# A change to a kernel

A Trainium2 kernel in raw Bass. Each change is traced through the code before it is run; then its result is given, and at the end why.

## The inputs

From the reference program:

~~~python
D_MODEL = 1024
BATCH = 1
SEQ = 256
DEPTH = 1
ATT_HEADS = 8
ATT_HEAD_DIM = 64
ATT_WIDTH = ATT_HEADS * ATT_HEAD_DIM
MOBA_BLOCK = 256
MOBA_TOPK = 3
MOBA_QBLOCK = 16
ROPE_THETA = 10000.0
HGRN_HEADS = 4
HGRN_KEY_DIM = 128
HGRN_VAL_DIM = 128
HGRN_FDIM = HGRN_HEADS * HGRN_KEY_DIM
HGRN_VDIM = HGRN_HEADS * HGRN_VAL_DIM
HGRN_CHUNK = 64
N_EXPERTS = 32
TOP_K = 4
D_EXPERT = 1024
SWIGLU_LIMIT = 7.0
SWIGLU_ALPHA = 1.702
MOE_BLOCK = 128
RMS_EPS = 1e-6
NEG = -1e30
IN_WIDTHS = [ATT_WIDTH, ATT_WIDTH, ATT_WIDTH,
             HGRN_FDIM, HGRN_FDIM, HGRN_VDIM, HGRN_VDIM,
             D_MODEL, D_MODEL]
D_IN = sum(IN_WIDTHS)
IN_SPLITS = list(np.cumsum(IN_WIDTHS)[:-1].tolist())
kernel_name = 'hybrid_moba_hgrn2_moe_block'
_drawn_inputs = setup_inputs
def setup_inputs(seed: int = 0) -> dict:
    key = jax.random.key(seed)
    ks = jax.random.split(key, 16)
    f32 = jnp.float32
    nrm = lambda k, shape, s: jax.random.normal(k, shape, f32) * s
    return {
        'x': jax.random.normal(ks[0], (BATCH, SEQ, D_MODEL), f32),
        'norm1_w': 1.0 + nrm(ks[1], (DEPTH, D_MODEL), 0.02),
        'w_in': nrm(ks[2], (DEPTH, D_MODEL, D_IN), D_MODEL ** -0.5),
        'moba_up': nrm(ks[3], (DEPTH, ATT_WIDTH, D_MODEL), ATT_WIDTH ** -0.5),
        'hgrn_lb_logits': nrm(ks[4], (DEPTH + 1, HGRN_FDIM), 0.1),
        'hgrn_norm_w': 1.0 + nrm(ks[5], (DEPTH, HGRN_VDIM), 0.02),
        'hgrn_up': nrm(ks[6], (DEPTH, HGRN_VDIM, D_MODEL), HGRN_VDIM ** -0.5),
        'w_out': nrm(ks[7], (DEPTH, D_MODEL, D_MODEL), D_MODEL ** -0.5),
        'norm2_w': 1.0 + nrm(ks[8], (DEPTH, D_MODEL), 0.02),
        'router_w': nrm(ks[9], (DEPTH, D_MODEL, N_EXPERTS), D_MODEL ** -0.5),
        'router_b': nrm(ks[10], (DEPTH, N_EXPERTS), 0.01),
        'w_gate_up': nrm(ks[11], (DEPTH, N_EXPERTS, D_MODEL, 2 * D_EXPERT), D_MODEL ** -0.5),
        'b_gate_up': nrm(ks[12], (DEPTH, N_EXPERTS, 2 * D_EXPERT), 0.01),
        'w_down': nrm(ks[13], (DEPTH, N_EXPERTS, D_EXPERT, D_MODEL), D_EXPERT ** -0.5),
        'b_down': nrm(ks[14], (DEPTH, N_EXPERTS, D_MODEL), 0.01),
        'final_norm_w': 1.0 + nrm(ks[15], (D_MODEL,), 0.02),
    }
def setup_inputs(seed=0):
    import zlib
    import numpy as np
    out = dict(_drawn_inputs(seed))
    spreads = {}
    factors = {'hgrn_lb_logits': 3.13,
     'hgrn_norm_w': 2.697,
     'b_gate_up': 8.0,
     'b_down': 8.0,
     'final_norm_w': 2.867}
    for name, (base, spread) in spreads.items():
        noise = np.random.default_rng([zlib.crc32(name.encode()), seed]).standard_normal(out[name].shape)
        drawn = base * np.exp(spread * noise) if base else spread * noise
        out[name] = __import__('jax').numpy.asarray(drawn.astype(out[name].dtype))
    for name, factor in factors.items():
        out[name] = (out[name] * factor).astype(out[name].dtype)
    return out
~~~

## The kernel

This version passes the check below. Parts that the changes do not touch are left out, as marked.

~~~python
import concourse.bass as bass
from concourse import mybir
from contextlib import ExitStack
F32 = mybir.dt.float32
F32R = mybir.dt.float32r
I32 = mybir.dt.int32
ALU = mybir.AluOpType
ACT = mybir.ActivationFunctionType
AX = mybir.AxisListType
P = 128
T = 256
TT = T // P
# ... lines 13 to 17 left out
E = 32
# ... lines 19 to 27 left out
PAIRS = E // 2
# ... lines 29 to 47 left out
AT_PIECE = {(p[0], p[1]): n for n, p in enumerate(PIECES)}
# ... lines 49 to 84 left out
class Steps:
    def __init__(self, eng, own):
        self.eng, self.own, self.count, self.last = eng, own, {}, None
    def did(self, ins, sem=None, by=1):
        sem = self.own if sem is None else sem
# ... lines 90 to 92 left out
        self.last = (sem, self.count[key])
    def settle(self):
        self.eng.wait_ge(*self.last)
def hybrid_block(nc, A, out):
    ctx = ExitStack()
    with ctx:
        def sb(name, shape, dt=F32):
            return ctx.enter_context(nc.sbuf_tensor(name, shape, dt))
        def sem(name):
            return ctx.enter_context(nc.semaphore(name))
# ... lines 103 to 141 left out
        X = sb("X", [P, TT, D])
        CST = sb("CST", [P, 256])
# ... lines 144 to 148 left out
        ident = CST[:, 0:128]
        iota = CST[:, 128:128 + CAP]
        rowtab = CST[:, 192:192 + 2 * E].rearrange("p (g e) -> p g e", g=2)
# ... lines 152 to 192 left out
        RB = EARLY[:, 432:432 + E]
        bias_raw = mpage(7)
        DN_B = mpage(1)[0:E, :]
# ... lines 196 to 208 left out
        wT = SELT[0:E, :]
# ... lines 210 to 216 left out
        def half_rows(tt, half):
            return rows_of(tt)[:, 512 * half:512 * half + 512].rearrange("p (k q) -> p q k", k=4)
# ... lines 219 to 251 left out
        PS = [ctx.enter_context(nc.psum_tensor(f"PS{b}", [P, 512], F32)) for b in range(BANKS)]
        acc = [[PS[2 * t + n] for n in range(2)] for t in range(TT)]
        gu = [PS[4], PS[5]]
        gath, multi = PS[6], PS[7]
        def bank(name):
            return PS[BANK_OF[AT_UNIT[name]]]
        def turned_mix(j):
            return bank(f"mT{j}")[:].rearrange("p (k t) -> p k t", k=4)
        x_loaded = [sem(f"x_loaded{tt}") for tt in range(TT)]
        small_loaded, lmask_loaded, n2w_loaded = sem("small_loaded"), sem("lmask_loaded"), sem("n2w_loaded")
        w_loaded = [sem(f"w_loaded{s}") for s in range(RING)]
        router_ready = sem("router_ready")
        moe_small_loaded, bias_loaded, fw_loaded = sem("moe_small_loaded"), sem("bias_loaded"), sem("fw_loaded")
        bias_hi_ready, bias_ready, pick_ready = sem("bias_hi_ready"), sem("bias_ready"), sem("pick_ready")
        bank_filled = sem("bank_filled")
        drained_by = {"act": sem("drained_by_act"), "dve": sem("drained_by_dve")}
        act_step, dve_step, pool_step = sem("act_step"), sem("dve_step"), sem("pool_step")
        pool_ready, at_moved, at_ready = sem("pool_ready"), sem("at_moved"), sem("at_ready")
        eps_ready, root_ready, xn_ready = sem("eps_ready"), sem("root_ready"), sem("xn_ready")
        f_ready, logf_ready, sgq_ready = sem("f_ready"), sem("logf_ready"), sem("sgq_ready")
        dec_in_ready, dec_ready = sem("dec_in_ready"), sem("dec_ready")
        lb_in_ready, lb_ready = sem("lb_in_ready"), sem("lb_ready")
        diff_ready, decay_ready, kq_ready, kx_ready, qk_ready = (
            sem(n) for n in ("diff_ready", "decay_ready", "kq_ready", "kx_ready", "qk_ready"))
        q_roped, k_roped = sem("q_roped"), sem("k_roped")
        dx_ready, dx_exp, mix_step = sem("dx_ready"), sem("dx_exp"), sem("mix_step")
        round_moved, fin_step = sem("round_moved"), sem("fin_step")
        smax_ready, exp_ready, prob_ready = sem("smax_ready"), sem("exp_ready"), sem("prob_ready")
        osq_ready, rms_ready, sig_ready, yb_ready = (
            sem(n) for n in ("osq_ready", "rms_ready", "sig_ready", "yb_ready"))
        root2_ready, rstd2_ready, xn2_ready = sem("root2_ready"), sem("rstd2_ready"), sem("xn2_ready")
        first_sel_ready, x_regrouped = sem("first_sel_ready"), sem("x_regrouped")
        lgmax_ready, lgexp_ready, mask_ready, wts_ready, rounds_ready = (
            sem(n) for n in ("lgmax_ready", "lgexp_ready", "mask_ready", "wts_ready", "rounds_ready"))
        root3_ready, rstd_ready, out_ready, out_stored, last_y_ready = (
            sem(n) for n in ("root3_ready", "rstd_ready", "out_ready", "out_stored", "last_y_ready"))
        squared, pool_scaled = sem("squared"), sem("pool_scaled")
        ident_loaded = sem("ident_loaded")
        hi_ready, lo_ready = sem("hi_ready"), {"dve": sem("lo_ready_dve"), "pool": sem("lo_ready_pool")}
        hT_hi_ready, hT_lo_ready = sem("hT_hi_ready"), sem("hT_lo_ready")
# ... lines 292 to 298 stand in the diff
        part_loaded = [sem(f"part_loaded{n}") for n in range(3)]
        weights_used = sem("weights_used")
        selw_ready = sem("selw_ready")
        sel_ready, selT_filled, selT_drained = sem("sel_ready"), sem("selT_filled"), sem("selT_drained")
        gath_filled, hTe_ready = sem("gath_filled"), sem("hTe_ready")
        gu_filled, gu_drained = sem("gu_filled"), sem("gu_drained")
        gate_ready, sigm_ready, act_ready = sem("gate_ready"), sem("sigm_ready"), sem("act_ready")
        up_ready = sem("up_ready")
        actT_filled, actT_ready = sem("actT_filled"), sem("actT_ready")
        y_filled, y_ready, moe_done = sem("y_filled"), sem("y_ready"), sem("moe_done")
        def filled(eng, name):
            eng.wait_ge(bank_filled, AT_UNIT[name] + 1)
        def wait_drained(eng, name):
            who, n = drained(name)
            eng.wait_ge(drained_by[who], n)
        wi = A["w_in"].rearrange("l (k p) n -> p (l k) n", p=P)
        load_src = {"mu": A["moba_up"].rearrange("l (k p) n -> p (l k) n", p=P),
                    "hu": A["hgrn_up"].rearrange("l (k p) n -> p (l k) n", p=P)}
        wo = A["w_out"].rearrange("l (k p) n -> p (l k) n", p=P)
        load_src["wo0"], load_src["wo1"] = wo[:, :, 0:512], wo[:, :, 512:1024]
        for g in range(11):
            load_src[g] = wi[:, :, g * GROUP:(g + 1) * GROUP]
        last_unit = {FB: "f1", QB: "q1", QA: "qa1", KA: "ka1", VA: "va1", IB: "ib1", GB: "g1", GA0: "ga1",
                     GA1: "ga3", GB0: "gb1", GB1: "gb3", "mu": "mu3", "hu": "hu3", "wo0": "wo10", "wo1": "wo11"}
        wgu = A["w_gate_up"].rearrange("l e (u p k) n -> (l e) u p (k n)", p=P, k=4)
        wdn = A["w_down"].rearrange("l e (p c) n -> (l e) p (c n)", p=P)
        gu_slot = [slots(n).rearrange("p (k n) -> p k n", k=2) for n in range(SLOTS)]
        dn_slot = [slots(n).rearrange("p (k n) -> p k n", k=4) for n in range(SLOTS)]
        def ring(j, m):
            return m
        def by_slots(j, m, first_round):
            return not first_round or j < 2 or j == PAIRS - 1
        def odd_loads(m, first_round, pairs=PAIRS):
            return sum(1 for j in range(pairs) if by_slots(j, m - 1, first_round))
        def unit_src(e, m):
            src = wgu[e + m // 4, m % 4 // 2] if m < 8 else wdn[e + (m - 8) // 2]
# ... lines 335 to 344 left out
        def _(sp):
# ... lines 346 to 352 left out
            for n, what in enumerate(LOADS):
# ... lines 354 to 359 left out
                if what == "wo0":
                    filled(sp, "ya1")
                    for x in range(4):
                        sp.dma_start(bias_raw[E * x:E * x + E, :],
# ... lines 364 to 410 left out
                    sp.wait_ge(weights_used, p * 8 + (m - m // 4 if m < 8 else 6 + (m - 8) // 2) + 1)
            def load_pair(p, e, j, first_round, stop=12):
                for m in range(0, stop, 2):
                    if by_slots(j, m, first_round):
                        for n in (m, m + 1):
                            if first_round and j == 1 and n == 0:
                                sp.wait_ge(first_half_used, 1)
                                sp.dma_start(slots(0)[:, 0:2048], slot_src(e, 0)[:, 0:2048]).then_inc(first_half_loaded, 16)
                                used(0, 0)
                                sp.dma_start(slots(0)[:, 2048:], slot_src(e, 0)[:, 2048:4096]).then_inc(slot_loaded[0], 16)
                                continue
                            used(p + (n - SLOTS) // 12, (n - SLOTS) % 12)
                            load(e, j, n)
                    else:
                        for n in (m, m + 1):
                            used(p + (n - SLOTS) // 12, (n - SLOTS) % 12)
                        load_unit(e, j, m)
            last = PAIRS - 1
            for j in range(1, last):
                load_pair(j, 2 * j, j, True)
            load_pair(last, E - 2, last, True, stop=10)
            parts = [(10, 0, 2, slot_loaded[10]), (10, 2, 4, part_loaded[0]),
                     (11, 0, 2, slot_loaded[11]), (11, 2, 3, part_loaded[1]), (11, 3, 4, part_loaded[2])]
            for m, c0, c1, done in parts:
                if c0 == 0:
                    used(last + (m - SLOTS) // 12, (m - SLOTS) % 12)
                sp.dma_start(slots(ring(last, m))[:, 1024 * c0:1024 * c1],
                             slot_src(E - 2, m)[:, 1024 * c0:1024 * c1]).then_inc(done, 16)
            sp.wait_ge(rounds_ready, 1)
            most = sp.value_load(CMI[0:1, 0:1], min_val=0, max_val=T)
            with sp.If(most > CAP):
                with sp.Fori(1, ROUNDS) as r:
                    with sp.If(most > r * CAP):
                        for m in range(12):
                            used(r * PAIRS - 1, m)
                            load(0, 0, m)
                        for j in range(1, PAIRS):
                            load_pair(r * PAIRS + j, 2 * j, j, False)
            sp.wait_ge(x_free, 1)
            sp.dma_start(FW, A["final_norm_w"].unsqueeze(0).to_broadcast([P, D])).then_inc(fw_loaded, 16)
            for (tt, half), ready in (((0, 0), (out_ready, 1)), ((0, 1), (pool_scaled, 1)), ((1, 1), (out_ready, 2))):
                c = slice(512 * half, 512 * half + 512)
                sp.wait_ge(*ready)
                sp.dma_start(out[0, tt * P:(tt + 1) * P, c], OUT[:, tt, c]).then_inc(out_stored, 16)
            sp.wait_ge(out_stored, 16 * 2 * TT)
        @block.gpsimd
        def _(pool):
            st = Steps(pool, pool_step)
            st.did(nc.gpsimd.memset(reset, 1.0))
            st.settle()
            nc.gpsimd.memset(reset.rearrange("p (c t) -> p c t", t=CHUNK)[:, :, 0:1], 0.0).then_inc(pool_ready, 1)
            nc.gpsimd.memset(page(14), 0.0).then_inc(pool_ready, 1)
            pool.wait_ge(cst_loaded, 48)
            for raw, units, done in ((qraw, "qa", q_roped), (kraw, "ka", k_roped)):
                for tt in range(TT):
                    wait_drained(pool, f"{units}{tt}")
                    r4 = raw[:, 512 * tt:512 * tt + 512].rearrange("p (h f c) -> p h f c", h=HEADS, f=2)
                    t1 = rt1[:, 512 * tt:512 * tt + 512].rearrange("p (h f c) -> p h f c", h=HEADS, f=2)
                    t2 = rt2[:, 512 * tt:512 * tt + 512].rearrange("p (h f c) -> p h f c", h=HEADS, f=2)
                    cs = rcos[:, tt, :].unsqueeze(1).to_broadcast([P, HEADS, 32])
                    sn = rsin[:, tt, :].unsqueeze(1).to_broadcast([P, HEADS, 32])
                    st.settle()
                    for f in range(2):
                        nc.gpsimd.tensor_tensor(t1[:, :, f, :], r4[:, :, f, :], cs, ALU.mult)
                        ins = nc.gpsimd.tensor_tensor(t2[:, :, f, :], r4[:, :, 1 - f, :], sn, ALU.mult)
                    st.did(ins)
                    st.settle()
                    nc.gpsimd.tensor_tensor(r4[:, :, 0, :], t1[:, :, 0, :], t2[:, :, 0, :], ALU.subtract)
                    st.did(nc.gpsimd.tensor_tensor(r4[:, :, 1, :], t1[:, :, 1, :], t2[:, :, 1, :], ALU.add), done)
            pool.wait_ge(k_roped, TT)
            pool.wait_ge(at_moved, 1)
            nc.gpsimd.memset(AT[CHUNK:P, :, 0, :], 0.0).then_inc(at_ready, 1)
            def regroup(to, x):
                for half in range(2):
                    c = slice(512 * half, 512 * half + 512)
                    ins = nc.gpsimd.tensor_copy(to[:, c].rearrange("p (k q) -> p q k", k=4),
                                                x[:, c].rearrange("p (q k) -> p q k", k=4))
                return ins
# ... lines 489 to 498 left out
        def _(se):
# ... lines 500 to 639 left out
            for dst, src in ((RW.rearrange("p (u k) e -> p u k e", k=4), A["router_w"].rearrange("l (u p k) e -> p (l u) k e", p=P, k=4)),
                             (RB, A["router_b"].to_broadcast([P, E]))):
# ... lines 642 to 706 left out
            def pair(p, last=False):
                expert(p * 2, 0)
                se.wait_ge(selT_filled, p + 1)
                nc.scalar.copy(selT, gath[:, 0:T]).then_inc(selT_drained, 1)
                expert(p * 2 + 1, 1)
                drain_y(p * 2, 0)
                if last:
                    se.wait_ge(y_filled, p * 2 + 2)
                    nc.scalar.copy(Y[64:128, 0:512], gu[0][0:64, :]).then_inc(y_ready, 1)
                else:
                    drain_y(p * 2 + 1, 1)
            se.wait_ge(rounds_ready, 1)
            most = se.value_load(CMI[0:1, 0:1], min_val=0, max_val=T)
            with se.Fori(0, E // 2 - 1) as p:
                pair(p)
            pair(E // 2 - 1, last=True)
            with se.If(most > CAP):
                with se.Fori(1, ROUNDS) as r:
                    with se.If(most > r * CAP):
                        with se.Fori(0, E // 2) as p:
                            pair(r * (E // 2) + p)
            nc.scalar.activation(ssb[:, 0:1], eps, ACT.Sqrt)
            done = st.count[act_step.name]
            for tt in range(TT):
                for n in range(2):
                    se.wait_ge(moe_done, 2 * tt + n + 1)
                    nc.scalar.activation(out_junk, acc[tt][n][:], ACT.Square,
# ... lines 734 to 747 left out
        def _(ve):
# ... lines 749 to 781 left out
            st.did(v.tensor_scalar(lbm, lbd, 1.0, None, ALU.add))
# ... lines 783 to 785 left out
            st.did(v.tensor_scalar(oml, lb, -1.0, 1.0, ALU.mult, ALU.add))
# ... lines 787 to 791 left out
            for h in range(GH):
                c = slice(T * h, T * h + T)
                st.did(v.tensor_scalar(bcum[:, c], kf[:, c], oml[:, h:h + 1], lb[:, h:h + 1], ALU.mult, ALU.add), f_ready if h == GH - 1 else None)
            st.settle()
            st.did(v.tensor_scalar(kf[:], bcum[:], -1.0, 1.0, ALU.mult, ALU.add))
# ... lines 797 to 805 left out
            st.did(v.tensor_tensor_scan(bcum[:], reset, logf[:], 0.0, ALU.mult, ALU.add), dec_in_ready)
# ... lines 807 to 887 left out
            def softmax_max(h):
# ... lines 889 to 892 left out
                drain(f"sc{h}", v.tensor_tensor(s, bank(f"sc{h}")[:, 0:384], amask, ALU.add))
# ... lines 894 to 946 left out
            def mix(j):
# ... lines 948 to 951 left out
                st.did(v.tensor_tensor(ga[:, c], ga[:, c], gb[:, c], ALU.add), mix_step)
# ... lines 953 to 966 left out
            st.did(v.tensor_tensor(bias_parts[2 * E:4 * E], bias_raw[2 * E:4 * E], bias_parts[2 * E:4 * E], ALU.subtract),
                   bias_ready)
            mixed_lo(3)
            def residual(tt, n):
                name = f"wo{tt}{n}"
                filled(ve, name)
                xs = half_rows(tt, n)
                drain(name, v.tensor_tensor(xs, bank(name)[:].rearrange("p (q k) -> p q k", k=4), xs, ALU.add))
# ... lines 975 to 977 left out
            def highest(tt):
# ... lines 979 to 983 left out
                drain(f"lg{tt}", v.scalar_tensor_tensor(out=lt, in0=bank(f"lg{tt}")[:, 0:E], scalar=rstd[:, tt:tt + 1], in1=RB,
                                                        op0=ALU.mult, op1=ALU.add))
# ... lines 986 to 988 left out
            def chosen(tt):
                lt, g, q = lg[:, tt, :], gt[:, tt, :], eq[:, tt, :]
                v4 = top8[:, tt, TOPK - 1:TOPK].to_broadcast([P, E])
# ... lines 992 to 995 left out
                st.did(v.tensor_tensor_scan(mask[:, tt, :], q, q, 0.0, ALU.add, ALU.bypass))
                st.settle()
                st.did(v.tensor_scalar(need[:, tt:tt + 1], cgt[:, tt:tt + 1], -1.0, float(TOPK), ALU.mult, ALU.add))
# ... lines 999 to 1002 left out
                st.did(v.tensor_tensor(mask[:, tt, :], g, q, ALU.add), mask_ready)
            def first_places(tt):
                filled(ve, f"pos{tt}")
                st.settle()
                drain(f"pos{tt}", v.scalar_tensor_tensor(out=posm[:, tt, :], in0=bank(f"pos{tt}")[:, 0:E], scalar=1.0,
                                                         in1=mask[:, tt, :], op0=ALU.add, op1=ALU.mult))
# ... lines 1009 to 1017 left out
            st.did(v.tensor_tensor(RW, RW, n2w.unsqueeze(2).to_broadcast([P, KD, E]), ALU.mult), router_ready)
# ... lines 1019 to 1033 left out
                    for f in range(2):
                        ins = v.tensor_scalar(sel[:, tt, CAP * f:CAP * f + CAP], iota[:, 0:CAP],
                                              posm[:, tt, bass.ds(e + f, 1)], rstd[:, tt:tt + 1],
                                              ALU.is_equal, ALU.mult)
                ins.then_inc(sel_ready, 1)
            def select_weighted(e):
                for tt in range(TT):
                    for f in range(2):
                        ins = v.tensor_scalar(selw[:, tt, CAP * f:CAP * f + CAP], iota[:, 0:CAP],
                                              posm[:, tt, bass.ds(e + f, 1)], wts[:, tt, bass.ds(e + f, 1)],
                                              ALU.is_equal, ALU.mult)
                ins.then_inc(selw_ready, 1)
            def bias_selector(e):
                rows = rowtab[:, :, bass.ds(e, 2)].unsqueeze(3).to_broadcast([P, 2, 2, CAP])
                return v.tensor_copy(pick.rearrange("p f g s -> p g f s"), rows)
            def drain_gathered(p):
                for part, src in enumerate((gath, multi if isinstance(p, int) and p == 0 else gu[0])):
                    ve.wait_ge(gath_filled, p * 2 + part + 1)
                    v.tensor_tensor(hTe[:, 4 * part:4 * part + 4, :], src[:].rearrange("p (k s) -> p k s", k=4),
                                    n2w[:, 4 * part:4 * part + 4].unsqueeze(2).to_broadcast([P, 4, P]),
                                    ALU.mult).then_inc(hTe_ready, 1)
            def activate(i, b, half):
                ve.wait_ge(gu_filled, i * 2 + half + 1)
                g2 = gu[half][:].rearrange("p (n f) -> p n f", f=2)
                v.tensor_scalar(gate[b], g2[:, :, 0], LIMIT, None, ALU.min).then_inc(gate_ready, 1)
                if half:
                    ve.wait_ge(act_ready, i * 2 + 1)
                v.tensor_scalar(up[b], g2[:, :, 1], LIMIT, -LIMIT, ALU.min, ALU.max).then_inc(gu_drained, 1)
                ve.wait_ge(gu_drained, i * 2 + half + 3)
                v.scalar_tensor_tensor(out=up[b], in0=up[b], scalar=1.0, in1=gate[b],
                                       op0=ALU.add, op1=ALU.mult).then_inc(up_ready, 1)
                ve.wait_ge(up_ready, i * 2 + half + 1)
                ve.wait_ge(sigm_ready, i * 2 + half + 1)
                v.tensor_tensor(act[b].rearrange("p (c q) -> p q c", c=8)[:, 32 * half:32 * half + 32, :],
                                up[b].rearrange("p (q c) -> p q c", c=8), sg.rearrange("p (q c) -> p q c", c=8),
                                ALU.mult).then_inc(act_ready, 1)
# ... lines 1070 to 1076 stand in the diff
                if not last:
                    select_weighted(e)
# ... lines 1079 to 1084 stand in the diff
                if not last:
                    bias_selector(e + 2)
                    drain_gathered(p + 1)
            st.did(v.tensor_copy(marks[:, 1:2], eps), gu_drained)
            st.did(v.tensor_copy(marks[:, 2:3], eps), gu_drained)
            drain_gathered(0)
            st.did(bias_selector(0), pick_ready)
            ve.wait_ge(lgexp_ready, TT)
            st.did(v.tensor_tensor(cum, cum, mask, ALU.mult))
            st.settle()
            st.did(v.reduce_sum(wsum, cum, AX.X))
            st.settle()
            st.did(v.reciprocal(wrec, wsum))
            st.settle()
            st.did(v.tensor_tensor(wts, cum, wrec.unsqueeze(2).to_broadcast([P, TT, E]), ALU.mult), wts_ready)
            filled(ve, "all")
            drain("all", v.reduce_max(CM, bank("all")[:, 0:E], AX.X))
            st.settle()
            st.did(v.tensor_copy(CMI[0:1, 0:1], CM[0:1, 0:1]), rounds_ready)
            filled(ve, "wT")
            drain("wT", v.tensor_copy(wT, bank("wT")[0:E, 0:T]))
            st.settle()
# ... lines 1107 to 1113 stand in the diff
                with ve.Fori(1, ROUNDS) as r:
                    with ve.If(most > r * CAP):
                        v.tensor_scalar(posm, posm, -float(CAP), None, ALU.add).then_inc(round_moved, 1)
                        bias_selector(0)
                        ve.wait_ge(round_moved, r)
                        select(0)
                        drain_gathered(r * (E // 2))
                        with ve.Fori(0, E // 2 - 1) as p:
                            pair(r * (E // 2) + p, p * 2)
                        pair(r * (E // 2) + (E // 2 - 1), E - 2, last=True)
            f = Steps(ve, fin_step)
            def weigh(tt, n):
                ve.wait_ge(squared, 2 * tt + n + 1)
                c = slice(512 * n, 512 * n + 512)
                f.did(v.tensor_tensor(OUT[:, tt, c], acc[tt][n][:], FW[:, c], ALU.mult))
            def inverse_root(tt):
                ve.wait_ge(root3_ready, tt + 1)
                f.did(v.reciprocal(rstd[:, tt:tt + 1], rroot[:, tt:tt + 1]), rstd_ready)
                f.settle()
            ve.wait_ge(fw_loaded, 16)
            weigh(0, 0)
            weigh(0, 1)
            inverse_root(0)
            f.did(v.tensor_scalar(OUT[:, 0, 0:512], OUT[:, 0, 0:512], rstd[:, 0:1], None, ALU.mult), out_ready)
            weigh(1, 0)
            inverse_root(1)
            f.did(v.scalar_tensor_tensor(out=OUT[:, 1, 512:1024], in0=acc[1][1][:], scalar=rstd[:, 1:2], in1=FW[:, 512:1024],
                                         op0=ALU.mult, op1=ALU.mult), out_ready)
        @block.tensor
        def _(pe):
            mm, tr = nc.tensor.matmul, nc.tensor.transpose
            n_unit = [0]
            def claim(name):
                for user in BANK_USER[name]:
                    wait_drained(pe, user)
                return bank(name)
# ... lines 1150 to 1163 left out
            def transposed(name, tt, j):
                ps = begin(name)
                for a in range(4):
                    k = 4 * j + a
                    ins = tr(ps[:, P * a:P * a + P], XN[:, tt, P * k:P * k + P], ident)
# ... lines 1169 to 1171 left out
            end(tr(begin("rows")[:, 0:20], ROWS[0:20, :], ident[0:20, 0:20]))
# ... lines 1173 to 1177 left out
            for tt in range(TT):
                for j in range(2):
                    wait_drained(pe, f"xT{tt}{j}")
                for a in range(2):
                    for k in range(KD):
                        ins = mm(ps[:, T * a + P * tt:T * a + P * tt + P], w[:, k, P * a:P * a + P],
# ... lines 1184 to 1188 left out
            def split_T(name, what, j):
# ... lines 1190 to 1193 left out
                for a in range(2):
                    for w, x in ((w_h, hT_hi), (w_l, hT_hi), (w_h, hT_lo)):
# ... lines 1196 to 1199 left out
                        for k in range(KD):
                            ins = mm(ps[:, T * a:T * a + T], w[:, k, P * a:P * a + P], x[:, k, :],
                                     start=(k == 0 and w is w_h and x is hT_hi), stop=(k == KD - 1 and x is hT_lo))
                end(ins)
            def split(name, what, tt, hi=hT_hi, lo=hT_lo, lo_there=(hT_lo_ready, 1), kn=KD, half=0):
                ps = begin(name)
                last = AT_PIECE[what, 2 * half + 1]
                s, (buf, _) = LOADS.index(what) % RING, PIECES[last][3]
# ... lines 1208 to 1210 left out
                pe.wait_ge(hi_ready, last + 1)
                for k in range(kn):
                    mm(ps[:].rearrange("p (j n) -> p j n", j=2), hi[:, k, rows], w_h[:, k, 2 * half:2 * half + 2],
                       start=(k == 0), stop=False)
                wait_lo(what, 2 * half + 1)
                for k in range(kn):
                    mm(ps[:], hi[:, k, rows], w_l[:, k], start=False, stop=False)
                pe.wait_ge(*lo_there)
                for k in range(kn):
                    ins = mm(ps[:].rearrange("p (j n) -> p j n", j=2), lo[:, k, rows], w_h[:, k, 2 * half:2 * half + 2],
# ... lines 1221 to 1225 left out
            def level(name):
# ... lines 1227 to 1238 left out
                for h in range(GH):
                    if name == "X":
                        ins = mm(ps[:, P * h:P * h + P], lhs[:, h, 0:P], rhs[:, h, P:T], start=True, stop=True)
                    elif name == "L6":
                        for b in range(2):
                            c = C * (GH * b + h)
                            ins = mm(ps[0:C, c:c + C], lhs[:, h, P * b:P * b + C],
                                     rhs[:, h, P * b + C:P * b + P], start=True, stop=True)
                    else:
                        for b in range(2):
                            for o in (0, C):
                                c = slice(P * b + o, P * b + o + C)
                                ins = mm(ps[o:o + C, C * (GH * b + h):C * (GH * b + h) + C], lhs[:, h, c], rhs[:, h, c],
                                         start=True, stop=True)
                end(ins)
            def turned(raw, u):
                for j in range(2):
                    ps = begin(f"{u}{j}")
                    for a in range(2):
                        for tt in range(TT):
                            c = 512 * tt + P * (2 * j + a)
                            ins = tr(ps[:, T * a + P * tt:T * a + P * tt + P], raw[:, c:c + P], ident)
                    end(ins)
            def scores(h):
                both = begin(f"sc{h}"), bank(f"sc{h + 1}")
                claim(f"sc{h + 1}")
                for c, q, k in ((0, 0, 0), (128, 1, 1), (256, 1, 0)):
                    for f, ps in enumerate(both):
                        r = slice(64 * f, 64 * f + 64)
                        ins = mm(ps[:, c:c + P], qT[r, h // 2, P * q:P * q + P], kT[r, h // 2, P * k:P * k + P],
# ... lines 1269 to 1273 left out
            def probs_T(h):
                ps = begin(f"pT{h}")
                pe.wait_ge(prob_ready, h + 1)
                for a in range(3):
                    ins = tr(ps[:, P * a:P * a + P], SM[:, h % 4, P * a:P * a + P], ident)
                end(ins)
            def recurrent_out(j):
                ps = begin(f"o{j}")
                for a in range(2):
                    h, o = 2 * j + a, T * a
                    c = slice(P * h, P * h + P)
                    for b in range(2):
                        ins = mm(ps[:, o + P * b:o + P * b + P], ib[:, b, c],
                                 AT[:, GH * b + h].rearrange("p f t -> p (f t)"), start=True, stop=(b == 0))
                    ins = mm(ps[:, o + P:o + T], ib[:, 0, c], CT[:, h, :], start=False, stop=True)
# ... lines 1289 to 1326 left out
            for j in range(2):
                ps = begin(f"ms{j}")
                pe.wait_ge(osq_ready, j + 1)
                end(mm(ps[:], ones, sq[:, 512 * j:512 * j + 512], start=True, stop=True))
# ... lines 1331 to 1334 left out
            for j in range(2):
                ps = begin(f"ya{j}")
                for a in range(2):
                    for q, k, c in ((0, 0, 0), (1, 1, 128), (1, 0, 256)):
                        for f in range(2):
                            h = 4 * j + 2 * a + f
                            ins = mm(ps[64 * f:64 * f + 64, T * a + P * q:T * a + P * q + P],
# ... lines 1342 to 1347 left out
            def turn_mix(j):
                ps = begin(f"mT{j}")
                pe.wait_ge(mix_step, j + 1)
                for a in range(4):
                    c = unit_cols(j).start + P * a
                    ins = tr(ps[:, P * a:P * a + P], ga[:, c:c + P], ident)
# ... lines 1354 to 1361 left out
            def mixed():
# ... lines 1363 to 1365 left out
                def high_and_rest(tt, kh):
                    pe.wait_ge(mix_hi_ready, 2 * kh + tt + 1)
                    ks = range(4 * kh, 4 * kh + 4)
                    for k in ks:
                        mm(ps[tt][:], mix_hi[:, k, P * tt:P * tt + P], w_h[:, k], start=(k == 0), stop=False)
                    wait_lo("wo0", kh)
                    for k in ks:
                        mm(ps[tt][:], mix_hi[:, k, P * tt:P * tt + P], w_l[:, k], start=False, stop=False)
                def low(tt, kh):
                    wait_drained(pe, f"mT{2 * kh + tt}")
                    for k in range(4):
                        ins = mm(ps[tt][:], mix_lo[kh][:, k, P * tt:P * tt + P], w_h[:, 4 * kh + k],
# ... lines 1378 to 1391 left out
            def keep_clock(free_bank, cols):
                mm(free_bank[:, 0:cols], ident, rows_of(0)[:, 0:cols], start=True, stop=True)
            w1_h = hi_b.rearrange("p (k n) -> p k n", k=KD)
            w1_l = w_lo[LOADS.index("wo1") % RING].rearrange("p (k n) -> p k n", k=KD)
            def high1(ps, tt, kh):
                pe.wait_ge(hi_ready, AT_PIECE["wo1", kh] + 1)
                for k in range(4 * kh, 4 * kh + 4):
                    mm(ps[:], mix_hi[:, k, P * tt:P * tt + P], w1_h[:, k], start=(k == 0), stop=False)
            def rest1(ps, tt, kh):
                wait_lo("wo1", kh)
                for k in range(4 * kh, 4 * kh + 4):
                    mm(ps[:], mix_hi[:, k, P * tt:P * tt + P], w1_l[:, k], start=False, stop=False)
            def low1(ps, tt, kh):
                for k in range(4 * kh, 4 * kh + 4):
                    ins = mm(ps[:], mix_lo[kh][:, k - 4 * kh, P * tt:P * tt + P], w1_h[:, k], start=False, stop=(k == KD - 1))
                return ins
            def turned_x1(tt, half):
                ps = claim(f"x1T{tt}{half}")
                wait_drained(pe, f"wo{tt}{half}")
                for a in range(4):
                    c = 512 * half + P * a
                    ins = tr(ps[:, P * a:P * a + P], rows_of(tt)[:, c:c + P], ident)
                end(ins, f"x1T{tt}{half}")
            def logits(tt, half):
                ps = claim(f"lg{tt}") if half == 0 else bank(f"lg{tt}")
                wait_drained(pe, f"x1T{tt}{half}")
                for k in range(4 * half, 4 * half + 4):
                    ins = mm(ps[:, 0:E], HT[:, k, P * tt:P * tt + P], RW[:, k, :], start=(k == 0), stop=(k == KD - 1))
                if half:
                    end(ins, f"lg{tt}")
            def places(tt):
                ps = claim(f"pos{tt}")
                if tt:
                    mm(ps[:, 0:E], ones, mask[:, 0, :], start=True, stop=False)
                pe.wait_ge(mask_ready, tt + 1)
                end(mm(ps[:, 0:E], ucum, mask[:, tt, :], start=(tt == 0), stop=True), f"pos{tt}")
            def hidden(tt, k):
                return rows_of(tt)[:, P * k:P * k + P]
            def first_gather(tt, part):
                for a in range(4):
                    ins = mm((multi if part else gath)[:, P * a:P * a + P], hidden(tt, 4 * part + a), sel[:, tt, :],
                             start=(tt == 0 and a == 0), stop=(tt == 1), skip_group_check=True)
# ... lines 1434 to 1469 left out
            def gather(p):
                pe.wait_ge(sel_ready, p + 1)
                for part, dst in enumerate((gath, gu[0])):
                    for a in range(4):
                        for tt in range(TT):
                            ins = mm(dst[:, P * a:P * a + P], hidden(tt, 4 * part + a), sel[:, tt, :],
                                     start=(tt == 0), stop=(tt == TT - 1))
                    ins.then_inc(gath_filled, 1)
            def totals():
                ps = bank("all")
                for tt in range(TT):
                    ins = mm(ps[:, 0:E], ones, mask[:, tt, :], start=(tt == 0), stop=(tt == TT - 1))
# ... lines 1482 to 1484 left out
                for tt in range(TT):
                    ins = tr(ps[0:E, P * tt:P * tt + P], wts[:, tt, 0:E], ident)
                end(ins, "wT")
            def combine(tiles=range(TT)):
                for tt in tiles:
                    for n in range(2):
                        ins = mm(acc[tt][n][:], selT[:, P * tt:P * tt + P], Y[:, 512 * n:512 * n + 512],
                                 start=False, stop=True, skip_group_check=True)
                return ins
            def arrived(at, m):
# ... lines 1495 to 1500 left out
                if m % 2 == 0:
                    pe.wait_ge(slot_loaded[m], 16 * (j + 1) if isinstance(r, int) else r * (16 * PAIRS) + 16 * (j + 1))
# ... lines 1503 to 1507 left out
                else:
                    pe.wait_ge(slot_loaded[m], r * (16 * PAIRS) + 16 * (odd_loads(m, True) - PAIRS + j + 1))
                return slot
            def gate_up(at, i, m, b, opening, between=None):
                tok = slice(CAP * b, CAP * b + CAP)
                def one(half, k, slot, kk):
                    for g in range(2):
                        c = 1024 * g + 512 * half
                        ins = mm(gu[half][64 * g:64 * g + 64, :], hTe[:, k, tok], gu_slot[slot][:, kk, c:c + 512],
                                 start=(k == 0), stop=(k == KD - 1))
                    return ins
                for s in range(4):
# ... lines 1520 to 1522 left out
                    if s < 3:
                        for kk in range(2):
# ... lines 1525 to 1528 left out
                            if opening and m == 0 and s == 0 and kk == 0:
                                ins.then_inc(first_half_used, 1)
                        ins.then_inc(weights_used, 1)
                        if s == 2:
# ... lines 1533 to 1535 left out
                            for half in range(2):
                                mm(gu[half][:], pick[:, b].rearrange("p g s -> p (g s)"),
                                   bias_parts[:, 512 * half:512 * half + 512], start=False, stop=False,
                                   skip_group_check=True)
# ... lines 1540 to 1547 left out
                        between(s)
            def act_T(i, b):
                pe.wait_ge(act_ready, i * 2 + 2)
                if b:
                    pe.wait_ge(gu_drained, i * 2 + 4)
                else:
                    pe.wait_ge(y_ready, i + 1)
                if not isinstance(i, int):
                    tr((gu[1] if b else multi)[:, 0:P], act[b][:, 0:P], ident)
                for c in range(8):
                    for g in range(2):
                        rows, cols = slice(64 * g, 64 * g + 64), slice(64 * c, 64 * c + 64)
                        ins = mm((gu[1] if b else multi)[rows, cols], act[b][rows, cols], ident[rows, rows],
                                 start=True, stop=True)
                ins.then_inc(actT_filled, 1)
            def down(at, i, m, b, between=False, final=False):
                pe.wait_ge(actT_ready, i + 1)
                if b and not final:
                    pe.wait_ge(y_ready, i + 1)
                dst = gu[0] if final else multi
                for kh in range(2):
                    slot = arrived(at, m + kh)
                    for k in range(4):
                        if final and k >= 2 and (kh, k) != (0, 3):
                            pe.wait_ge(part_loaded[kh * (k - 1)], 16)
                        for n in range(2):
                            ins = mm(dst[64 * n:64 * n + 64, :], actT[b][:, 4 * kh + k, :],
                                     dn_slot[slot][:, k, 512 * n:512 * n + 512],
                                     start=(kh == 0 and k == 0), stop=(kh == 1 and k == 3))
                    ins.then_inc(y_filled if kh else weights_used, 1)
                    if between and kh == 0:
                        act_T(i + 1, 1)
            def start_acc(n):
                if n == 0:
                    wait_drained(pe, "wT")
                    pe.wait_ge(moe_small_loaded, 16)
# ... lines 1584 to 1594 stand in the diff
                opening = first and isinstance(r, int)
                pe.wait_ge(hTe_ready, 1 if opening else p * 2 + 2)
                def former_sums(s):
                    if s == 1:
                        pe.wait_ge(y_ready, i + 1)
                        combine([0])
                gate_up(at, i, 0, 0, opening, between=former_sums if final else None)
                def selector_T():
                    pe.wait_ge(selw_ready, p + 1)
                    for tt in range(TT):
                        ins = tr(gath[:, P * tt:P * tt + P], selw[:, tt, :], ident)
                    ins.then_inc(selT_filled, 1)
                def first_sums(s):
                    start_acc(s)
                    if s == 0:
                        act_T(i, 0)
                    if s == 3:
                        selector_T()
                if opening:
                    gate_up(at, i + 1, 4, 1, False, between=first_sums)
                else:
                    pe.wait_ge(y_ready, i + 1)
                    ins = combine([1] if final else range(TT))
                    if only:
                        ins.then_inc(x_free, 1)
                    selector_T()
                    act_T(i, 0)
                    gate_up(at, i + 1, 4, 1, False)
                down(at, i, 8, 0, between=final)
                if not final:
                    act_T(i + 1, 1)
                pe.wait_ge(selT_drained, p + 1)
                if not last:
# ... lines 1628 to 1637 stand in the diff
                        if (tt, n) == (0, 1):
                            pe.wait_ge(last_y_ready, 1)
                        mm(acc[tt][n][:], selT[:, P * tt:P * tt + P], Y[:, 512 * n:512 * n + 512],
                           start=False, stop=True, skip_group_check=True).then_inc(moe_done, 1)
            pair(0, 0)
            pe.wait_ge(rounds_ready, 1)
            most = pe.value_load(CMI[0:1, 0:1], min_val=0, max_val=T)
            with pe.If(most < CAP + 1):
                other_pairs(True)
                pe.wait_ge(y_ready, E + 1)
                final_sums()
            with pe.Else():
                other_pairs(False)
                pe.wait_ge(y_ready, E + 1)
                pe.wait_ge(last_y_ready, 1)
                with pe.Fori(1, ROUNDS) as r:
                    with pe.If(most > r * CAP):
                        pe.wait_ge(gu_drained, r * (2 * E) + 2)
                        gather(r * PAIRS)
                        for j in range(PAIRS):
                            pair(r, j, last=(j == PAIRS - 1))
                        pe.wait_ge(y_ready, (r + 1) * E + 1)
                mm(gath[:, 0:CAP], ident, ident[:, 0:CAP], start=True, stop=True).then_inc(x_free, 1)
                final_sums()
_INS = ['x', 'norm1_w', 'w_in', 'moba_up', 'hgrn_lb_logits', 'hgrn_norm_w', 'hgrn_up', 'w_out', 'norm2_w', 'router_w',
        'router_b', 'w_gate_up', 'b_gate_up', 'w_down', 'b_down', 'final_norm_w']
def shape_constants():
    import numpy as np
    c = np.zeros((P, 1024), np.float32)
    r = np.arange(P)
    c[:, 0:128] = np.eye(P)
    c[:, 256:384] = r[:, None] < r[None, :]
    c[:, 128:128 + CAP] = 1 + np.arange(CAP)[None, :]
    for x in range(4):
        c[E * x:E * x + E, 192 + E * (x % 2):192 + E * (x % 2) + E] = np.eye(E)
    c[:, 384:512] = 1.0
# ... lines 1674 to 1702 left out
~~~

## The check

Each version is built for the chip and then run in the instruction-level simulator with its race detector on. The run must end, and the outputs must be finite and agree with the reference within bounds. A version can fail by a data race, a semaphore race, a deadlock, NaN or inf, wrong values, a read of memory that it has not written, or a refusal by the build. The simulator fills memory that was never written with NaN and refuses most reads of bytes that still belong to an earlier tile. The race detector takes semaphore waits and drains, with what follows from them, as order. Queue order serves between TensorE's matmuls and transposes, except in the row-tile case below; on another engine it does not order a compute instruction's write after an earlier compute instruction's read, whatever the distance. It also counts as data races, when nothing orders them, two engines on one PSUM bank and 32-partition quadrant, reads included; two matmuls from different row tiles of one tiling mode into one bank and quadrant; and two Pool instructions in which different Q7 cores both read or both write the same 16 partitions, the cores being counted from each operand's start partition. A wait on an engine's compute instruction covers its earlier compute instructions. Most reads of SBUF or PSUM bytes last written under another tensor's name are refused, padding included.

## Change 1, to the kernel above

~~~diff
--- before.py
+++ after.py
@@ -292,7 +292,7 @@
         mix_hi_ready = sem("mix_hi_ready")
         ya_lo_ready, o_ready, o_hi_ready = sem("ya_lo_ready"), sem("o_ready"), sem("o_hi_ready")
         first_loaded, cst_loaded, router_loaded = sem("first_loaded"), sem("cst_loaded"), sem("router_loaded")
-        first_half_used = sem("first_half_used")
+        first_half_used, residual_added = sem("first_half_used"), sem("residual_added")
         x_free, half_loaded, first_half_loaded = sem("x_free"), sem("half_loaded"), sem("first_half_loaded")
         half_used = {"wo0": sem("half_used_wo0"), "wo1": sem("half_used_wo1")}
         slot_loaded = [sem(f"slot_loaded{m}") for m in range(12)]
@@ -1070,7 +1070,14 @@
             def drain_actT(i, b):
                 ve.wait_ge(actT_filled, i + 1)
                 v.tensor_copy(actT[b], (gu[1] if b else multi)[:].rearrange("p (c s) -> p c s", c=8)).then_inc(actT_ready, 1)
-            def pair(p, e, last=False):
+            def add_residual():
+                ve.wait_ge(selT_filled, PAIRS)
+                for tt in range(TT):
+                    for n in range(2):
+                        sums = acc[tt][n][:].rearrange("p (q k) -> p q k", k=4)
+                        ins = v.tensor_tensor(sums, sums, half_rows(tt, n), ALU.add)
+                ins.then_inc(residual_added, 1)
+            def pair(p, e, last=False, first_round=False):
                 if last:
                     select_weighted(e)
                 activate(p * 2, 0, 0)
@@ -1079,6 +1086,8 @@
                     select(e + 2)
                 activate(p * 2, 0, 1)
                 drain_actT(p * 2, 0)
+                if last and first_round:
+                    add_residual()
                 activate(p * 2 + 1, 1, 0)
                 activate(p * 2 + 1, 1, 1)
                 drain_actT(p * 2 + 1, 1)
@@ -1107,7 +1116,7 @@
             most = ve.value_load(CMI[0:1, 0:1], min_val=0, max_val=T)
             with ve.Fori(0, E // 2 - 1) as p:
                 pair(p, p * 2)
-            pair(E // 2 - 1, E - 2, last=True)
+            pair(E // 2 - 1, E - 2, last=True, first_round=True)
             ve.wait_ge(y_filled, E)
             v.tensor_copy(Y[64:128, 512:1024], gu[0][64:128, :]).then_inc(last_y_ready, 1)
             with ve.If(most > CAP):
@@ -1584,11 +1593,6 @@
                 tt, half = n // 2, n % 2
                 mm(acc[tt][half][:], wT[:, P * tt:P * tt + P], DN_B[:, 512 * half:512 * half + 512],
                    start=True, stop=True, skip_group_check=True)
-            def add_residual():
-                for tt in range(TT):
-                    for n in range(2):
-                        mm(acc[tt][n][:].rearrange("p (q k) -> p q k", k=4), ident, half_rows(tt, n), start=False, stop=True,
-                           skip_group_check=True)
             def pair(r, j, last=False, final=False, only=False):
                 at, p, first = (r, j), j if isinstance(r, int) else r * PAIRS + j, isinstance(j, int) and j == 0
                 i = p * 2
@@ -1628,10 +1632,10 @@
                     gather(p + 1)
                 down(at, i + 1, 10, 1, final=final)
             def other_pairs(only):
-                add_residual()
                 with pe.Fori(1, PAIRS - 1) as j:
                     pair(0, j)
                 pair(0, PAIRS - 1, last=True, final=True, only=only)
+                pe.wait_ge(residual_added, 1)
             def final_sums():
                 for tt in range(TT):
                     for n in range(2):
~~~

### Trace

1. Hunks in order.
 - Hunk 1 adds the semaphore `residual_added`.
 - Hunk 2 adds a Vector `add_residual`: wait `selT_filled` >= PAIRS, four `tensor_tensor` adds, each reading and writing `acc[tt][n]` (PS[0..3]) with `half_rows(tt, n)`, then `residual_added` += 1. The Vector `pair` gains `first_round`.
 - Hunk 3 calls it in the last first-round pair, after `drain_actT(p * 2, 0)`.
 - Hunk 4 passes `first_round=True` for pair 15.
 - Hunk 5 removes the four TensorE identity matmuls that added the rows into `acc`.
 - Hunk 6 removes their call at the start of `other_pairs` and adds `pe.wait_ge(residual_added, 1)` after pair 15.

2. Semaphore counts. E = 32, so PAIRS = 16. `selector_T` increments `selT_filled` once per pair. In pair 15 its last transpose takes the count to 16, which is the value Vector waits for. `residual_added` gets one increment, because only `pair(E // 2 - 1, E - 2, last=True, first_round=True)` sets the flag; the call in later rounds uses the default False. TensorE waits for 1, reached once and never cleared.

3. Can the new waits close a cycle? In Vector's pair 15 (p = 15, i = 30), `drain_actT(30, 0)` waits `actT_filled` >= 31. TensorE issues `act_T(i, 0)` after `selector_T()`, so `selT_filled` is already 16 when Vector gets there. Vector then adds and goes on to `activate(31, 1, 0)`. TensorE meanwhile runs `gate_up(at, i + 1, ...)` and `down`, which need Vector's work but not the reverse. The new TensorE wait comes after all of pair 15. There is no cycle.

4. Are the sums in `acc` complete and quiet at the add? On TensorE, pair 15 is final: `former_sums(1)` runs `combine([0])`, then `combine([1])`, then `selector_T()`. These add pair 14's outputs, and all precede the increment of `selT_filled`. The wait therefore covers every earlier matmul into PS[0..3]. The next writes are in `final_sums`, behind `pe.wait_ge(residual_added, 1)`. ScalarE reads `acc` only after `moe_done`, which comes later still. While Vector works, TensorE uses `gu` (PS[4], PS[5]) and `multi` (PS[7]). No two engines meet in PS[0..3].

5. Does the last sum accumulate on Vector's data? The Trainium skill, on PSUM, says that Vector writes neither set nor clear the written bits, and that a matmul without a group start adds onto engine-written data where the bit is set. `start_acc` writes each whole bank with `start=True` and sets the bits; no later `start=True` goes to these banks before `final_sums`. The add is kept.

6. Operand rules and layout. One input is PSUM and one SBUF, the output is fp32 PSUM. Input and output are the same elements in the same order. `sums` is "p (q k) -> p q k" with k=4, and `half_rows` gives [128, 128, 4] from "p (k q) -> p q k". This is the pairing of the removed matmuls and of `residual`. The four adds touch four separate banks, so they have no hazard among themselves, and the last increment covers the earlier ones.

7. The moved read of the rows. Before the change, `half_rows` was read for the residual by TensorE at the head of `other_pairs`, ahead of pairs 1 to 15. Now Vector reads it during pair 15. Who writes those bytes before that? `residual(tt, n)` on Vector wrote them, many waits earlier, so the data are there. Who may write them afterwards? The free signal must be looked at.

8. `x_free`. With `most` at or below CAP, TensorE takes `other_pairs(True)`, so `only` is True. In pair 15:
 - `ins = combine([1] if final else range(TT))`
 - `if only: ins.then_inc(x_free, 1)`
 - `selector_T()`
 
 So `x_free` reaches 1 before `selT_filled` reaches 16. SP has `sp.wait_ge(x_free, 1)` and then `sp.dma_start(FW, A["final_norm_w"]...)`. Ahead of that load, nothing on SP waits for `residual_added` or any other Vector increment after the adds. The DMA can start while Vector has not yet begun to read the rows, since Vector still has to pass `actT_filled` >= 31 and the copy of `actT`.

9. Does FW share bytes with the rows? The definitions of `FW`, `rows_of` and `OUT` are left out. The printed uses narrow it. After `x_free` in the only-branch TensorE still reads `hTe`, `selw`, `selT`, `Y`, the weight slots, `act` and `pick`, so FW cannot lie in those. In the other branch `x_free` is incremented only after all rounds, whose `gather(r * PAIRS)` and in-loop gathers read `hidden(tt, k)`, that is `rows_of(tt)`. The last gather of the only-branch is `gather(15)` in pair 14, ahead of `x_free`. A signal called `x_free` that follows exactly the last reads of the hidden rows and guards a 4 KiB load fits a buffer laid over those rows. `sel` would also fit by its reads, but not by the name.

10. Could another wait on SP order the DMA after Vector's adds? Its earlier waits are `weights_used` values in the `used(...)` calls, and `rounds_ready`. The last slot loads wait on TensorE's use of former weights, before the second half of pair 15. None comes from the adds. The `fw_loaded` wait on Vector precedes `weigh` and orders only the use of FW. The DMA write against the Vector read is unordered.

11. Which branch runs? 256 tokens times 4 choices over 32 experts average 32 per expert, so a maximum above 64 is improbable. In the Else branch, `x_free` follows `other_pairs(False)` and its wait on `residual_added`, so that path would be ordered. The inputs favour the first branch.

12. Later writers. `OUT` is written by Vector in `weigh` after `squared`, and ScalarE writes `out_junk` after `moe_done`; both follow `residual_added` through TensorE. Only the FW load escapes the order.

13. Weighing. Counts, banks, written bits, layout and progress close. What remains is the free signal, which covered TensorE's reads of the rows but not the Vector reads that now come after it. If FW lies over the rows, the load of `final_norm_w` and `half_rows` in `add_residual` have no order between them, which the detector should report first; wrong values would come second. The forecast is a data race, with the unseen place of FW as the remaining doubt.

Verdict before the run: it fails with a data race (chance of passing: 17 in 100).

### Result

The version failed with a data race.

~~~text
RaceCondition: Single-core race (core 0)
READ(X) without proper synchronization with prior op WRITE(X) that updates fw_loaded to 16, but this READ only waited on fw_loaded >= 0. The prior op is SDMA packets on HWDGE queue of SP (qSPDynamicHW) engines 0,1,2,3,4,5,6,7,8,9,10,11,12,13,14,15 (#151 on engine 0).
Prior Instruction I-1364 :  SP DMACopy wait:S[x_free]>=1 out=[dt.float32@X_set:[[2048, 128], [1, 1024]]] in=[dt.float32@in_final_norm_w_dram_set:[[0, 128], [1, 1024]]] queue=qSPDynamicHW mode=Copy oob_is_err=True cce_op=AluOpType.bypass single_packet=False ant_dge_precooked=True  update:S[fw_loaded]+=16
Current Instruction I-2531 : DVE TensorTensor out=[dt.float32@PS2_set:[[512, 128], [1, 512]]] in=[dt.float32@PS2_set:[[512, 128], [1, 512]], dt.float32@X_set:[[2048, 128], [1, 128], [128, 4]]] op=AluOpType.add 
~~~

## Trying a fix

Step 8 found this fault. I-1364 is SP's load of `FW`, which waits only for `x_free` >= 1; I-2531 is the DVE add on PS2, `acc[1][0]`, reading `half_rows(1, 0)`. Both name `X_set`, which settles step 9. SP must also wait for `residual_added`, while `x_free` still covers later-round gathers.

~~~diff
--- before.py
+++ after.py
@@ -448,4 +448,5 @@
                             load_pair(r * PAIRS + j, 2 * j, j, False)
             sp.wait_ge(x_free, 1)
+            sp.wait_ge(residual_added, 1)
             sp.dma_start(FW, A["final_norm_w"].unsqueeze(0).to_broadcast([P, D])).then_inc(fw_loaded, 16)
             for (tt, half), ready in (((0, 0), (out_ready, 1)), ((0, 1), (pool_scaled, 1)), ((1, 1), (out_ready, 2))):
~~~

The last of the four adds raises `residual_added`, so its wait covers all their reads of `X` before the load. The count reaches 1 once in either branch, and those adds need nothing SP issues later: slot and part loads come earlier, so no cycle appears. Later writes to `acc` already wait. The doubt left is a hidden second fault in left-out lines or in the adds on PSUM; it looks small. Chance of passing: 92 in 100.

The patched version passed the check.

The run confirms that the added wait on SP cures the reported race and that no second fault shows; the patched version was not run on a chip. The patch orders the load after all four adds in both branches and keeps the residual on Vector. It gives up the overlap of the `FW` load with those adds. In the other branch the wait adds no order, since `x_free` there already follows `residual_added`.

## Why change 1 failed

The deciding rule is the check's race rule: only waits and drains, with what follows from them, order a DMA's write against another engine's read.

Before the change, the residual was four TensorE matmuls at the head of `other_pairs`. The later `combine` that carries `x_free` is on the same engine, so its completion covered them.

A chip would be exposed too. The Trainium skill's overview says that engines run in parallel, synchronize only through semaphores, and that unsynced access to the same memory is a real hazard. The norm weights could be added in place of the residual rows (not run).

The trace in hindsight. The forecast was right. Steps 8 and 10 decided it. Step 9 placed `FW` over the rows by inference. Its words that the signal "follows exactly the last reads of the hidden rows" are true at most of TensorE's reads, the last of which is `gather(15)` in pair 14; they are false of the changed kernel as a whole, where Vector's adds read the rows after `x_free`. Step 4 is false for the other branch in saying that the next writes to `acc` are in `final_sums`: there the `combine` calls of the later rounds come first, also behind the wait on `residual_added`. Step 11's guess about the branch is likely right, because in the other branch `x_free` follows the wait on `residual_added`. Step 3 is false in saying that TensorE's `gate_up` and `down` need Vector's work "but not the reverse": `activate(31, 1, 0)` waits for `gu_filled` from `gate_up(at, i + 1, ...)`. There is still no cycle, because the adds wait only for `selT_filled`, which is complete before that `gate_up`. Step 10's list of SP's earlier waits is incomplete: it omits, among others, `filled(sp, "ya1")` and `first_half_used`, but none of the omitted waits comes from the adds, so its conclusion stands. The patched version leaves the adds as they are and passes, so the check does not contradict steps 4 to 6, which found no fault in them.

To carry over. When reads of a buffer move to another engine or to a later place, find each later write to those bytes, under whatever name, and check that its waits order it after the moved reads, through the old free signal or another one.
